# A change to a kernel

A Trainium2 kernel in Tile. Each change is traced through the code before it is run; then its result is given, and at the end why.

## The inputs

From the reference program:

~~~python
D_MODEL = 1024
BATCH = 1
SEQ = 2048
DEPTH = 1
DEC_BATCH = 1
DEC_SEQ = 256
PAST_LEN = 128
HEAD_DIM = D_MODEL // 16
N_HEADS = 8
N_KV_HEADS = 2
GQA_GROUP = N_HEADS // N_KV_HEADS
WINDOW = 128
BLOCK = 128
N_FOURIER_GROUPS = 4
FOURIER_GROUP_WIDTH = D_MODEL // 16
N_MEM = 256
N_MEM_HEADS = 4
ATTN_WIDTH = N_HEADS * HEAD_DIM
KV_WIDTH = N_KV_HEADS * HEAD_DIM
FOURIER_WIDTH = N_FOURIER_GROUPS * FOURIER_GROUP_WIDTH
MEM_WIDTH = N_MEM_HEADS * HEAD_DIM
MIX_WIDTH = ATTN_WIDTH + FOURIER_WIDTH + MEM_WIDTH
IN_WIDTH = ATTN_WIDTH + 2 * KV_WIDTH + FOURIER_WIDTH + MEM_WIDTH
D_FF = 4 * D_MODEL
EPS = 1e-6
NEG_INF = -1e30
kernel_name = "hymba_style_window_gqa_fnet_memory_encoder"
_drawn_inputs = setup_inputs
def setup_inputs(seed: int = 0) -> dict:
    key = jax.random.key(seed)
    ks = jax.random.split(key, 16)
    f32 = jnp.float32
    def gain(k, shape):
        return 1.0 + 0.02 * jax.random.normal(k, shape, f32)
    return {
        'x_prompt': jax.random.normal(ks[0], (BATCH, SEQ, D_MODEL), f32),
        'x_sample': jax.random.normal(ks[1], (DEC_BATCH, DEC_SEQ, D_MODEL), f32),
        'mem_prompt': jax.random.normal(ks[2], (BATCH, N_MEM, D_MODEL), f32),
        'mem_sample': jax.random.normal(ks[3], (DEC_BATCH, N_MEM, D_MODEL), f32),
        'g_mix': gain(ks[4], (DEPTH, D_MODEL)),
        'w_in': jax.random.normal(ks[5], (DEPTH, D_MODEL, IN_WIDTH), f32) * D_MODEL ** -0.5,
        'g_mem': gain(ks[6], (DEPTH, D_MODEL)),
        'w_mem_kv': jax.random.normal(ks[7], (DEPTH, D_MODEL, 2 * MEM_WIDTH), f32) * D_MODEL ** -0.5,
        'sinks': 0.5 * jax.random.normal(ks[8], (DEPTH, N_HEADS), f32),
        'g_grp': gain(ks[9], (DEPTH, MIX_WIDTH)),
        'w_out': jax.random.normal(ks[10], (DEPTH, MIX_WIDTH, D_MODEL), f32) * MIX_WIDTH ** -0.5,
        'g_ffn': gain(ks[11], (DEPTH, D_MODEL)),
        'w_ff1': jax.random.normal(ks[12], (DEPTH, D_MODEL, D_FF), f32) * D_MODEL ** -0.5,
        'w_ff2': jax.random.normal(ks[13], (DEPTH, D_FF, D_MODEL), f32) * D_FF ** -0.5,
        'g_final': gain(ks[14], (D_MODEL,)),
    }
def setup_inputs(seed=0):
    import zlib
    import numpy as np
    out = dict(_drawn_inputs(seed))
    spreads = {}
    factors = {'g_mix': 2.911,
     'g_mem': 4.924,
     'sinks': 36.392,
     'g_grp': 3.672,
     'g_ffn': 3.72,
     'g_final': 8.228}
    for name, (base, spread) in spreads.items():
        noise = np.random.default_rng([zlib.crc32(name.encode()), seed]).standard_normal(out[name].shape)
        drawn = base * np.exp(spread * noise) if base else spread * noise
        out[name] = __import__('jax').numpy.asarray(drawn.astype(out[name].dtype))
    for name, factor in factors.items():
        out[name] = (out[name] * factor).astype(out[name].dtype)
    return out
~~~

## The kernel

This version passes the check below. Parts that the changes do not touch are left out, as marked.

~~~python
from contextlib import ExitStack
import numpy as np
import concourse.bass as bass
import concourse.tile as tile
from concourse import mybir
from concourse._compat import with_exitstack
F32 = mybir.dt.float32
F32R = mybir.dt.float32r
BF16 = mybir.dt.bfloat16
AF = mybir.ActivationFunctionType
ALU = mybir.AluOpType
AX = mybir.AxisListType
PSUM = bass.MemoryType.PSUM
DRAM = bass.MemoryType.DRAM
P = 128
D = 1024
KT = D // P
S0, S1 = 2048, 256
T = S0 + S1
NB0, NB1 = S0 // P, S1 // P
NBLK = NB0 + NB1
NH, NMH, HD = 8, 4, 64
NQ = NH + NMH
INW = 1280
# ... lines 25 to 27 left out
BIG = 1e30
CH = 768
NCH = T // CH
CT = CH // P
# ... lines 32 to 38 left out
def _tables():
    ident = np.eye(P, dtype=np.float32)
# ... lines 41 to 44 left out
    bias = np.where(dist[:, None, :] <= P, slopes[None, :, None] * dist[:, None, :], np.float32(BIG))
    bias = np.ascontiguousarray(bias.astype(np.float32))
# ... lines 47 to 69 left out
def _channel_order():
    lo, mid, hi = [], [], []
# ... lines 72 to 80 left out
def trunk(ctx, tc, x, mem, w_in, w_mem, w_out, w1, w2, g_mix, g_mem, g_grp, g_ffn,
          g_final, sinks, ident_d, bias_d, cdft_d, seq_d, flip_d, y):
    nc = tc.nc
    pe, act, dve, pool, sp = nc.tensor, nc.scalar, nc.vector, nc.gpsimd, nc.sync
    def mm(out, lhsT, rhs, start, stop):
        pe.matmul(out, lhsT, rhs, start=start, stop=stop)
    def hi_of(out, src, scale=1.0):
        act.activation(out, src, AF.Copy, scale=scale)
    def lo_of(out, src, hi, eng=None):
        (eng or dve).tensor_tensor(out=out, in0=src, in1=hi.bitcast(F32), op=ALU.subtract)
    cpool = ctx.enter_context(tc.tile_pool(name="consts", bufs=1))
    dpool = ctx.enter_context(tc.tile_pool(name="scratch", bufs=1, space=DRAM))
    ident = cpool.tile([P, P], F32, name="ident")
# ... lines 94 to 96 left out
    Qd = dpool.tile([NBLK, P, NQ, P], F32R, name="Qd")
    Kd = dpool.tile([P, 2, 2, T], F32R, name="Kd")
    Vd = dpool.tile([NBLK, P, 2, 2, HD], F32R, name="Vd")
    Kmd = dpool.tile([2, P, NMH, 2, 2 * P], F32R, name="Kmd")
    Vmd = dpool.tile([2, P, 2, NMH, 2, HD], F32R, name="Vmd")
    Yd0 = dpool.tile([S0, 2 * P], F32, name="Yd0")
    Yd1 = dpool.tile([S1, 2 * P], F32, name="Yd1")
    X2d = dpool.tile([T, D], F32, name="X2d")
# ... lines 105 to 116 stand in the diff
        def norm_transposed(src, gbc, name):
            xs = []
# ... lines 119 to 125 stand in the diff
                dve.scalar_tensor_tensor(out=xt, in0=xt, scalar=st, in1=gbc, op0=ALU.mult, op1=ALU.mult)
                xs.append(xt)
            hh, hl = [], []
            for kp in range(KT // 2):
                ps = pst.tile([P, 2, 2, P], F32, tag="t", name=f"tp_{name}_{kp}")
                for j in range(2):
                    for i in range(2):
                        k = 2 * kp + j
# ... lines 134 to 142 left out
        def proj_T(ps, wh, wl, hh, hl):
            for k in range(KT):
                mm(ps, wh(k), hh[k], k == 0, False)
                mm(ps, wh(k), hl[k], False, False)
                mm(ps, wl(k), hh[k], False, k == KT - 1)
        def proj_N(ps, wh, wl, hh, hl, i):
            t = slice(i * P, (i + 1) * P)
            for k in range(KT):
                mm(ps, hh[k][:, t], wh(k), k == 0, False)
                mm(ps, hh[k][:, t], wl(k), False, False)
                mm(ps, hl[k][:, t], wh(k), False, k == KT - 1)
# ... lines 154 to 156 left out
        for kq in range(2):
            wm.append([fpool.tile([P, 4, 512], F32R, tag="F8", bufs=5, name=f"wm{c}_{kq}") for c in "hl"])
# ... lines 159 to 173 left out
        for r in range(2):
            if r == 1:
                memT.append(norm_transposed(mem[256:512, :], gmem, "m1"))
            hh, hl = memT[r]
# ... lines 178 to 192 left out
            psv = ps.rearrange("p i (h d) -> p i h d", h=NMH)
# ... lines 194 to 196 left out
        for k in range(KT):
            wh = apool.tile([P, INW], F32R, name=f"winh_{k}")
            wl = apool.tile([P, INW], F32R, name=f"winl_{k}")
            for a, b in ((0, 640), (640, 1280)):
                s = stage4k(f"wins_{k}_{a}")
                sp.dma_start(s[:, 0:b - a], w_in[k * P:(k + 1) * P, a:b])
                hi_of(wh[:, a:b], s[:, 0:b - a])
                lo_of(wl[:, a:b], s[:, 0:b - a], wh[:, a:b])
# ... lines 205 to 226 stand in the diff
                    pg = psg.tile([P, 2, 2, P], F32, tag="g", name=f"pg_{g}")
                    for i in range(2):
                        for m in range(2):
                            t = slice(i * P, (i + 1) * P)
# ... lines 231 to 238 stand in the diff
                    lo_of(kt[:, 1], ps[:, 0], kt[:, 0])
                    for dup in range(2):
                        for kv in range(2):
# ... lines 242 to 248 stand in the diff
                                 vt.rearrange("p b v l d -> p b (v l d)").bitcast(F32))
                else:
                    q = apool.tile([P, 2, 2, 2, P], F32R, tag="Qs", bufs=2, name=f"q_{g}_{mp}")
                    qv = q.rearrange("p b j e t -> p e j b t")
                    pv = ps.rearrange("p j (b t) -> p j b t", b=2)
                    for e in range(2):
                        a = slice(e * HD, (e + 1) * HD)
                        o = slice((1 - e) * HD, (2 - e) * HD)
                        for j in range(2):
                            act.activation(qv[a, e, j], pv[a, j], AF.Copy, scale=-0.125)
                            dve.scalar_tensor_tensor(out=qv[o, e, j], in0=pv[a, j], scalar=-0.125,
                                                     in1=qv[a, e, j].bitcast(F32), op0=ALU.mult, op1=ALU.subtract)
                    h0 = {0: 0, 1: 4, 4: 8}[mp]
                    sp.dma_start(Qd[2 * g:2 * g + 2, :, h0:h0 + 4].rearrange("b p h t -> p b (h t)").bitcast(F32),
                                 q.rearrange("p b j e t -> p b (j e t)").bitcast(F32))
        for g in range(8):
            group(g)
        flip = fpool.tile([P, P], F32, name="flip")
# ... lines 267 to 277 stand in the diff
            seq = fpool.tile([P, 2, 2, P], F32R, tag="seq", bufs=2, name=f"seq_{ti}")
            pool.dma_start(seq, seq_d[ti])
            Mh = fpool.tile([P, 2, 2, P], F32R, tag="Mh", bufs=2, name=f"Mh_{ti}")
            Ml = fpool.tile([P, 2, 2, P], F32R, tag="Ml", bufs=2, name=f"Ml_{ti}")
            po = psg.tile([P, 2, P], F32, tag="g", name=f"po_{ti}")
            if M2 is not None:
                M = M1
# ... lines 285 to 298 left out
            yr = fpool.tile([P, 256], F32, tag="yr", bufs=2, name=f"yr_{ti}")
            qs = fpool.tile([P, 2, 62], F32, tag="qs", bufs=1, name=f"qs_{ti}")
            act.activation(qs, po[:, :, 66:128], AF.Copy)
            sub(yr[:, 0:124].rearrange("p (m c) -> p m c", m=2), po[:, :, 0:62], qs)
            add(yr[:, 132:256].rearrange("p (m c) -> p m c", m=2), po[:, :, 0:62], qs)
            act.activation(yr[:, 124:132].rearrange("p (m c) -> p m c", m=2), po[:, :, 62:66], AF.Copy)
            st = fpool.tile([P, 1], F32, tag="fst", bufs=2, name=f"fst_{ti}")
# ... lines 306 to 330 stand in the diff
        fg = f8("ffg")
        for j in range(1, 4):
            sub(fg[:, j - 1], o[:, j], o[:, 8 - j])
            add(fg[:, j + 2], o[:, j], o[:, 8 - j])
        f = lambda j: fg[:, j - 1]
        gg = lambda j: fg[:, j + 2]
        a = lambda j: ab[:, j]
# ... lines 338 to 347 left out
        p_, q_, pi_, qi_, r_, s_, ri_, si_ = (w[:, i] for i in range(8))
# ... lines 349 to 358 left out
        A, B = slice(0, 66), slice(66, 128)
        def pair(t1, re, ni_pos, ni_neg):
# ... lines 361 to 383 left out
        bneg = fpool.tile([P, 2 * P], F32, name="bneg")
        dve.tensor_scalar(out=bneg, in0=b(2), scalar1=-1.0, scalar2=0.0, op0=ALU.mult, op1=ALU.add)
        pair(2, lin(v[:, 4], C2, b(0), PL), lin(v[:, 5], C2, b(2), PL), lin(v[:, 5], -C2, bneg, PL))
        pair(6, lin(v[:, 4], -C2, b(0), PL), lin(v[:, 5], C2, bneg, PL), lin(v[:, 5], -C2, b(2), PL))
        z1 = fpool.tile([P, 2, 2 * P], F32, tag="M", bufs=2, name="z1")
        add(z1[:, 0], X1[:, 0], X1[:, 1])
        sub(z1[:, 1], X1[:, 0], X1[:, 1])
# ... lines 391 to 402 stand in the diff
        sp.dma_start(nsink, sinks.partition_broadcast(P))
# ... lines 404 to 434 stand in the diff
            sp.dma_start(km.bitcast(F32), Kmd[r].bitcast(F32))
# ... lines 436 to 523 stand in the diff
                                     op0=ALU.mult, op1=ALU.mult)
        def stage_e(B):
# ... lines 526 to 559 stand in the diff
                try:
                    next(feed[0])
# ... lines 562 to 625 stand in the diff
            return xs
        def transpose_tile(XT, xs, c, i):
            for g in range(2):
                t = ps_t.tile([P, 4, P], F32, tag="t", name=f"tf_{c}_{i}_{g}")
                for j in range(4):
                    pe.transpose(t[:, j], xs[:, (4 * g + j) * P:(4 * g + j + 1) * P], ident)
                h = XT[0][:, 4 * g:4 * g + 4, i * P:(i + 1) * P]
                l = XT[1][:, 4 * g:4 * g + 4, i * P:(i + 1) * P]
                hi_of(h, t)
# ... lines 635 to 641 stand in the diff
                    yield from transpose_tile(XT, xs, c, i)
            return XT, gen()
        GF = 2
        def ffn1(c, XT, f):
# ... lines 646 to 652 stand in the diff
                ns = slice(n * half, (n + 1) * half)
                for k in range(KT):
                    mm(ps, hv[:, k], XT[0][:, k, ns], k == 0, False)
# ... lines 656 to 665 stand in the diff
            return (hh, hl) + w
        def ffn2(c, acc, j, parts, side):
            for i in range(CT):
                ts_ = slice(i * P, (i + 1) * P)
                for n in range(2):
                    ns = slice(n * 512, (n + 1) * 512)
                    ps = ps_y.tile([P, 512], F32, tag="y", name=f"y_{c}_{j}_{i}_{n}")
                    last = len(parts) - 1
                    for q, (hh, hl, wh, wl) in enumerate(parts):
                        mm(ps, hh[:, ts_], wh[:, ns], q == 0, False)
                        mm(ps, hh[:, ts_], wl[:, ns], False, False)
                        mm(ps, hl[:, ts_], wh[:, ns], False, q == last)
                    if j == 0:
                        dve.tensor_copy(acc[i][:, ns], ps)
                    else:
                        add(acc[i][:, ns], acc[i][:, ns], ps)
                    if side is not None:
                        next(side, None)
                if j == NF // GF - 1:
# ... lines 685 to 694 stand in the diff
            sp.dma_start(y[r0:r0 + P, :], at)
        XT, g = make_xt(0)
# ... lines 697 to 703 stand in the diff
                parts = [ffn1(c, XT, j * GF + q) for q in range(GF)]
                if j == NF // GF - 1 and c + 1 < NCH:
                    XTn, side = make_xt(c + 1)
                if prev is not None:
                    ffn2(c, acc, j - 1, prev, side)
                prev = parts
            ffn2(c, acc, NF // GF - 1, prev, side)
            if c + 1 < NCH:
# ... lines 712 to 717 stand in the diff
    v = {n: np.asarray(a) for n, a in inputs.items()}
    order = _channel_order()
    rows = np.concatenate([np.arange(512), 512 + order, np.arange(768, 1024)])
    ident, bias, cdft, seq = _tables()
    feeds = [
        ("x", np.concatenate([v["x_prompt"][0], v["x_sample"][0]], axis=0)),
        ("mem", np.concatenate([v["mem_prompt"][0], v["mem_sample"][0]], axis=0)),
# ... lines 725 to 743 left out
    for name, a in feeds:
        a = np.ascontiguousarray(a)
        arrays[f"in_{name}_dram"] = a
        args.append(nc.dram_tensor(f"in_{name}_dram", a.shape, mybir.dt.from_np(a.dtype), kind="ExternalInput").ap())
# ... lines 748 to 753 left out
~~~

## The check

Each version is built for the chip and then run in the instruction-level simulator with its race detector on. The run must end, and the outputs must be finite and agree with the reference within bounds. A version can fail by a data race, a semaphore race, a deadlock, NaN or inf, wrong values, a read of memory that it has not written, or a refusal by the build. The simulator fills memory that was never written with NaN and refuses most reads of bytes that still belong to an earlier tile. Tile gives a tile its slot at its first write; tiles of one tag take their slots in the order in which the code first writes them, while other ready work may be reordered; a deadlock over slots is found when the kernel is built.

## Change 1, to the kernel above

~~~diff
--- before.py
+++ after.py
@@ -105,12 +105,16 @@
     def rstd_of(st, width):
         pool.tensor_scalar(out=st, in0=st, scalar1=1.0 / width, scalar2=EPS, op0=ALU.mult, op1=ALU.add)
         pool.tensor_tensor(out=st, in0=st, in1=mhalf[:, 0:1], op=ALU.pow)
-    with ExitStack() as ph:
-        fpool = ph.enter_context(tc.tile_pool(name="four", bufs=1))
-        apool = ph.enter_context(tc.tile_pool(name="inproj", bufs=1))
-        pst = ph.enter_context(tc.tile_pool(name="ps_t", bufs=2, space=PSUM))
-        psm = ph.enter_context(tc.tile_pool(name="ps_m", bufs=4, space=PSUM))
-        psg = ph.enter_context(tc.tile_pool(name="ps_g", bufs=2, space=PSUM))
+    def region(stack, side, name, bufs=1, space=None):
+        kw = {} if space is None else {"space": space}
+        return stack.enter_context(tc.tile_pool(name=name, bufs=bufs, side=side, reuse_waits="tile", **kw))
+    left, right = ExitStack(), ExitStack()
+    if True:
+        fpool = region(left, "left", "four")
+        psg = region(left, "left", "ps_g", 2, PSUM)
+        apool = region(right, "right", "inproj")
+        pst = region(right, "right", "ps_t", 2, PSUM)
+        psm = region(right, "right", "ps_m", 4, PSUM)
         cdft = apool.tile([P, 2, P], F32R, name="cdft")
         def stage4k(name):
             return apool.tile([P, D], F32, tag="x", bufs=4, name=name)
@@ -119,7 +123,7 @@
             for i in range(2):
                 xt = stage4k(f"x_{name}_{i}")
                 sp.dma_start(xt, src[i * P:(i + 1) * P, :])
-                jk = apool.tile([P, D], BF16, tag="junk", bufs=1, name=f"jk_{name}_{i}")
+                jk = apool.tile([P, D], BF16, tag="Ks", bufs=1, name=f"jk_{name}_{i}")
                 st = apool.tile([P, 1], F32, tag="st", bufs=4, name=f"st_{name}_{i}")
                 act.activation(jk, xt, AF.Square, accum_out=st)
                 rstd_of(st, D)
@@ -205,22 +209,28 @@
             win.append((wh, wl))
         def winc(c, lo, hi):
             return lambda k: win[k][c][:, lo:hi]
-        X = [fpool.tile([P, 8, 2 * P], F32, tag="F8", bufs=5, name=f"X{i}") for i in range(2)]
+        def f8(name):
+            return fpool.tile([P, 8, 2 * P], F32, tag="F8", bufs=5, name=name)
+        TT = dve.tensor_tensor
+        def add(o, a, b):
+            TT(out=o, in0=a, in1=b, op=ALU.add)
+        def sub(o, a, b):
+            TT(out=o, in0=a, in1=b, op=ALU.subtract)
+        X = f8("X")
+        fe, fo = f8("fe"), f8("fo")
         X1 = fpool.tile([P, 2, 2 * P], F32, name="X1")
         def group(g):
             hh, hl = norm_transposed(x[g * 256:(g + 1) * 256, :], gmix, f"x{g}")
             cs = slice(g * 256, (g + 1) * 256)
             for mp in (3, 2, 0, 1, 4):
                 ps = psm.tile([P, 2, 256], F32, tag="m", name=f"pj_{g}_{mp}")
-                if mp == 2:
-                    proj_T(ps[:, 0], winc(0, 512, 640), winc(1, 512, 640), hh, hl)
-                    for i in range(2):
-                        proj_N(ps[:, 1, i * P:(i + 1) * P], winc(0, 640, 768), winc(1, 640, 768), hh, hl, i)
-                else:
+                if True:
                     for j in range(2):
                         m = 2 * mp + j
                         proj_T(ps[:, j], winc(0, m * P, (m + 1) * P), winc(1, m * P, (m + 1) * P), hh, hl)
                 if mp == 3:
+                    if g >= 4:
+                        xg = X1 if g == 8 else fpool.tile([P, 2, 2 * P], F32, tag="xg", bufs=1, name=f"xg_{g}")
                     u = [apool.tile([P, 2, 256], F32R, tag=f"u{c}", bufs=1, name=f"u{c}_{g}") for c in "hl"]
                     hi_of(u[0], ps)
                     lo_of(u[1], ps, u[0])
@@ -231,8 +241,12 @@
                             mm(pg[:, i, m], u[0][:, m, t], cdft[:, 0], True, False)
                             mm(pg[:, i, m], u[0][:, m, t], cdft[:, 1], False, False)
                             mm(pg[:, i, m], u[1][:, m, t], cdft[:, 0], False, True)
-                    dst = X[g // 4][:, (g % 4) * 2:(g % 4) * 2 + 2] if g < 8 else X1
+                    dst = X[:, g * 2:g * 2 + 2] if g < 4 else xg
                     act.activation(dst, pg.rearrange("p i m c -> p i (m c)"), AF.Copy)
+                    if 4 <= g < 8:
+                        js = slice(2 * (g - 4), 2 * (g - 4) + 2)
+                        add(fe[:, js], X[:, js], dst)
+                        sub(fo[:, js], X[:, js], dst)
                 elif mp == 2:
                     kt = apool.tile([P, 2, 256], F32R, tag="Ks", bufs=1, name=f"ks_{g}")
                     hi_of(kt[:, 0], ps[:, 0])
@@ -242,7 +256,12 @@
                             sp.dma_start(Kd[dup * HD:(dup + 1) * HD, kv, :, cs].bitcast(F32),
                                          kt[kv * HD:(kv + 1) * HD].bitcast(F32))
                     vt = apool.tile([P, 2, 2, 2, HD], F32R, tag="Vs", bufs=1, name=f"vs_{g}")
-                    psv = ps[:, 1].rearrange("p (i v d) -> p i v d", i=2, v=2)
+                    vT = apool.tile([P, 256], F32, tag="vT", bufs=1, name=f"vT_{g}")
+                    act.activation(vT, ps[:, 1], AF.Copy)
+                    pv = pst.tile([P, 2, P], F32, tag="t", name=f"pv_{g}")
+                    for i in range(2):
+                        pe.transpose(pv[:, i], vT[:, i * P:(i + 1) * P], ident)
+                    psv = pv.rearrange("p i (v d) -> p i v d", v=2)
                     hi_of(vt[:, :, :, 0], psv)
                     lo_of(vt[:, :, :, 1], psv, vt[:, :, :, 0])
                     sp.dma_start(Vd[2 * g:2 * g + 2].rearrange("b p v l d -> p b (v l d)").bitcast(F32),
@@ -267,11 +286,6 @@
         sp.dma_start(flip, flip_d)
         ggf = fpool.tile([P, 256], F32, name="ggf")
         sp.dma_start(ggf, g_grp[512:768].partition_broadcast(P))
-        TT = dve.tensor_tensor
-        def add(o, a, b):
-            TT(out=o, in0=a, in1=b, op=ALU.add)
-        def sub(o, a, b):
-            TT(out=o, in0=a, in1=b, op=ALU.subtract)
         def axpy(o, a, c, b, op):
             dve.scalar_tensor_tensor(out=o, in0=a, scalar=c, in1=b, op0=ALU.mult, op1=op)
         def emit_tile(ti, M1, M2, outs):
@@ -306,25 +320,21 @@
             jk = fpool.tile([P, 256], BF16, tag="fjk", bufs=1, name=f"fjk_{ti}")
             act.activation(jk, yr, AF.Square, accum_out=st)
             rstd_of(st, 256)
-            yn = fpool.tile([P, 256], F32, tag="yn", bufs=3, name=f"yn_{ti}")
+            yn = fpool.tile([P, 256], F32, tag="yn", bufs=2, name=f"yn_{ti}")
             dve.scalar_tensor_tensor(out=yn, in0=yr, scalar=st, in1=ggf, op0=ALU.mult, op1=ALU.mult)
             sp.dma_start(outs[0], yn)
             if len(outs) > 1:
-                ym = fpool.tile([P, 256], F32, tag="yn", bufs=3, name=f"ym_{ti}")
+                ym = fpool.tile([P, 256], F32, tag="yn", bufs=2, name=f"ym_{ti}")
                 for a, b, n in ((0, 132, 124), (124, 124, 8), (132, 0, 124)):
                     dve.scalar_tensor_tensor(out=ym[:, a:a + n], in0=yr[:, b:b + n], scalar=st,
                                              in1=ggf[:, a:a + n], op0=ALU.mult, op1=ALU.mult)
                 pr = psg.tile([P, 256], F32, tag="g", name=f"pr_{ti}")
                 pe.matmul(pr, flip, ym, start=True, stop=True)
-                yf = fpool.tile([P, 256], F32, tag="yn", bufs=3, name=f"yf_{ti}")
+                yf = fpool.tile([P, 256], F32, tag="yn", bufs=2, name=f"yf_{ti}")
                 act.activation(yf, pr, AF.Copy)
                 sp.dma_start(outs[1], yf)
-        def f8(name):
-            return fpool.tile([P, 8, 2 * P], F32, tag="F8", bufs=5, name=name)
-        e, o = f8("fe"), f8("fo")
-        add(e, X[0], X[1])
-        sub(o, X[0], X[1])
         group(8)
+        e, o = fe, fo
         ab = f8("fab")
         add(ab[:, 0:4], e[:, 0:4], e[:, 4:8])
         sub(ab[:, 4:8], e[:, 0:4], e[:, 4:8])
@@ -391,12 +401,12 @@
         Yv1 = Yd1.rearrange("(t r) c -> r t c", r=2)
         for t1 in range(2):
             emit_tile(9 + t1, z1[:, t1], None, [Yv1[t1]])
-    with ExitStack() as ph:
-        bp = ph.enter_context(tc.tile_pool(name="mix", bufs=1))
-        ps_s = ph.enter_context(tc.tile_pool(name="ps_s", bufs=2, space=PSUM))
-        ps_t = ph.enter_context(tc.tile_pool(name="ps_tt", bufs=2, space=PSUM))
-        ps_o = ph.enter_context(tc.tile_pool(name="ps_o", bufs=2, space=PSUM))
-        ps_p = ph.enter_context(tc.tile_pool(name="ps_p", bufs=2, space=PSUM))
+    right.close()
+    if True:
+        bp = region(right, "right", "mix")
+        ps_s = region(right, "right", "ps_s", 2, PSUM)
+        ps_t = region(right, "right", "ps_tt", 2, PSUM)
+        ps_o = region(right, "right", "ps_o", 2, PSUM)
         bias = bp.tile([P, NH, 3 * P], F32, name="bias")
         sp.dma_start(bias, bias_d)
         nsink = bp.tile([P, NH], F32, name="nsink")
@@ -404,31 +414,27 @@
         dve.tensor_scalar(out=nsink, in0=nsink, scalar1=-1.0, scalar2=0.0, op0=ALU.mult, op1=ALU.add)
         ggrp = bp.tile([P, D], F32, name="ggrp")
         sp.dma_start(ggrp, g_grp.partition_broadcast(P))
-        so = []
-        for h in range(NH):
-            s = bp.tile([P, 386], F32, name=f"so{h}")
-            dve.tensor_copy(s[:, 0:1], nsink[:, h:h + 1])
-            dve.tensor_copy(s[:, 385:386], nsink[:, h:h + 1])
-            so.append(s)
-        def load_block(b):
-            first, last = b in (0, NB0), b in (NB0 - 1, NBLK - 1)
-            k0 = b if first else b - 1
-            nk = 3 - first - last
-            q = bp.tile([P, NQ, P], F32R, tag="q", bufs=2, name=f"qb_{b}")
-            sp.dma_start(q.bitcast(F32), Qd[b].bitcast(F32))
-            kk = bp.tile([P, 2, 2, 3 * P], F32R, tag="kk", bufs=2, name=f"kb_{b}")
-            sp.dma_start(kk[:, :, :, 0:nk * P].bitcast(F32), Kd[:, :, :, k0 * P:(k0 + nk) * P].bitcast(F32))
-            vv = bp.tile([P, 3, 2, 2, HD], F32R, tag="vv", bufs=2, name=f"vb_{b}")
-            sp.dma_start(vv[:, 0:nk].rearrange("p b v l d -> p b (v l d)").bitcast(F32),
-                         Vd[k0:k0 + nk].rearrange("b p v l d -> p b (v l d)").bitcast(F32))
-            yt = bp.tile([P, D], F32, tag="y", bufs=2, name=f"y_{b}")
-            r = b >= NB0
-            src = Yd1[(b - NB0) * P:(b - NB0 + 1) * P] if r else Yd0[b * P:(b + 1) * P]
-            sp.dma_start(yt[:, 512:768], src)
-            xt = bp.tile([P, D], F32, tag="xr", bufs=3, name=f"xr_{b}")
-            sp.dma_start(xt, x[b * P:(b + 1) * P, :])
-            stt = bp.tile([P, 32], F32, tag="stats", bufs=3, name=f"stats_{b}")
-            return dict(b=b, c0=P if first else 0, nk=nk, q=q, k=kk, v=vv, y=yt, x=xt, st=stt)
+        def load_pair(b0):
+            r = b0 >= NB0
+            first = b0 in (0, NB0)
+            last = b0 + 2 in (NB0, NBLK)
+            ka, kz = b0 - (not first), b0 + 2 + (not last)
+            nk = kz - ka
+            kk = bp.tile([P, 2, 2, 4 * P], F32R, tag="kk", bufs=2, name=f"kb_{b0}")
+            sp.dma_start(kk[:, :, :, 0:nk * P].bitcast(F32), Kd[:, :, :, ka * P:kz * P].bitcast(F32))
+            vv = bp.tile([P, 4, 2, 2, HD], F32R, tag="vv", bufs=2, name=f"vb_{b0}")
+            pair = []
+            for b in (b0, b0 + 1):
+                q = bp.tile([P, NQ, P], F32R, tag="q", bufs=3, name=f"qb_{b}")
+                sp.dma_start(q.bitcast(F32), Qd[b].bitcast(F32))
+                if b == b0:
+                    sp.dma_start(vv[:, 0:nk].rearrange("p b v l d -> p b (v l d)").bitcast(F32),
+                                 Vd[ka:kz].rearrange("b p v l d -> p b (v l d)").bitcast(F32))
+                lo = max(b - 1, ka)
+                hi = min(b + 2, kz)
+                stt = bp.tile([P, 40], F32, tag="stats", bufs=4, name=f"stats_{b}")
+                pair.append(dict(b=b, r=r, j0=lo - ka, nk=hi - lo, c0=(lo - b + 1) * P, q=q, k=kk, v=vv, st=stt))
+            return pair
         memkv = {}
         def load_mem(r):
             km = bp.tile([P, NMH, 2, 2 * P], F32R, tag="km", bufs=1, name=f"km_{r}")
@@ -436,88 +442,130 @@
             vm = bp.tile([P, 2, NMH, 2, HD], F32R, tag="vm", bufs=1, name=f"vm_{r}")
             sp.dma_start(vm.bitcast(F32), Vmd[r].bitcast(F32))
             memkv[r] = (km, vm)
-        wo = []
-        def load_wo(k):
-            wh = bp.tile([P, D], F32R, name=f"woh_{k}")
-            wl = bp.tile([P, D], F32R, name=f"wol_{k}")
-            s = bp.tile([P, D], F32, tag="xr", bufs=3, name=f"wos_{k}")
-            sp.dma_start(s, w_out[k * P:(k + 1) * P, :])
-            hi_of(wh, s)
-            lo_of(wl, s, wh, pool)
-            wo.append((wh, wl))
-        def stage_a(B, u):
+        def ptile(name):
+            return bp.tile([P, 512], F32, tag="p", bufs=4, name=name)
+        def pt_tile(name):
+            return bp.tile([P, 4, P], F32R, tag="pt", bufs=14, name=name)
+        def a_win(B, u):
+            b, st, n, c0 = B["b"], B["st"], B["nk"] * P, B["c0"]
+            s = ps_s.tile([P, 3 * P], F32, tag="s", name=f"s_{b}_{u}")
+            ks = slice(B["j0"] * P, B["j0"] * P + n)
+            for l in range(2):
+                mm(s[:, 0:n], B["q"][:, u], B["k"][:, u // 4, l, ks], l == 0, l == 1)
+            p = ptile(f"p_{b}_{u}")
+            dve.tensor_tensor_reduce(out=p[:, 0:n], in0=s[:, 0:n], in1=bias[:, u, c0:c0 + n],
+                                     scale=1.0, scalar=nsink[:, u:u + 1], op0=ALU.add, op1=ALU.min,
+                                     accum_out=st[:, u:u + 1])
+            act.activation(p[:, 0:n], p[:, 0:n], AF.Exp, bias=st[:, u:u + 1], scale=-1.0,
+                           accum_out=st[:, 12 + u:13 + u])
+            return p
+        def a_mem(pair, h):
+            b0 = pair[0]["b"]
+            km, _ = memkv[pair[0]["r"]]
+            s = ps_s.tile([P, 2, 256], F32, tag="s", name=f"sm_{b0}_{h}")
+            p = ptile(f"pm_{b0}_{h}")
+            for i, B in enumerate(pair):
+                for l in range(2):
+                    mm(s[:, i], B["q"][:, NH + h], km[:, h, l], l == 0, l == 1)
+            for i, B in enumerate(pair):
+                st, o = B["st"], NH + h
+                dve.tensor_reduce(out=st[:, o:o + 1], in_=s[:, i], axis=AX.X, op=ALU.min)
+                act.activation(p[:, i * 256:(i + 1) * 256], s[:, i], AF.Exp, bias=st[:, o:o + 1], scale=-1.0,
+                               accum_out=st[:, 12 + o:13 + o])
+            return p
+        def b_win(B, u, p):
+            b, nk = B["b"], B["nk"]
+            t = ps_t.tile([P, 4, P], F32, tag="t", name=f"t_{b}_{u}")
+            for j in range(nk):
+                pe.transpose(t[:, j], p[:, j * P:(j + 1) * P], ident)
+            if u % 4 == 0:
+                B["pt"] = [bp.tile([P, 3, 4, P], F32R, tag=f"pt{c}", bufs=2, name=f"pt{c}_{b}_{u}") for c in "hl"]
+            h, l = (x[:, 0:nk, u % 4] for x in B["pt"])
+            hi_of(h, t[:, 0:nk])
+            lo_of(l, t[:, 0:nk], h)
+        def b_mem(pair, h, p):
+            b0 = pair[0]["b"]
+            t = ps_t.tile([P, 2, 2, P], F32, tag="t", name=f"tm_{b0}_{h}")
+            for j in range(2):
+                for i in range(2):
+                    pe.transpose(t[:, j, i], p[:, i * 256 + j * P:i * 256 + (j + 1) * P], ident)
+            mh = bp.tile([P, 2, 256], F32R, tag="pmh", bufs=2, name=f"pmh_{b0}_{h}")
+            ml = bp.tile([P, 2, 256], F32R, tag="pml", bufs=2, name=f"pml_{b0}_{h}")
+            tv = t.rearrange("p j i t -> p j (i t)")
+            hi_of(mh, tv)
+            lo_of(ml, tv, mh)
+            return mh, ml
+        def evac_o(po, name):
+            ot = bp.tile([P, 4, P], F32, tag="ot", bufs=2, name=name)
+            act.activation(ot, po, AF.Copy)
+            return ot
+        def combine(B, heads, srcs, name):
+            st, yt = B["st"], B["y"]
+            po = ps_o.tile([P, 4, 2, HD], F32, tag="o", name=name)
+            for i, src in enumerate(srcs):
+                pe.transpose(po[:, i].rearrange("p l d -> p (l d)"), src, ident)
+            ol = bp.tile([P, 4, HD], F32, tag="ol", bufs=2, name=f"l{name}")
+            act.activation(ol, po[:, :, 1], AF.Copy)
+            c0 = heads * HD if heads < NH else 768
+            ys = yt[:, c0:c0 + 256].rearrange("p (h d) -> p h d", d=HD)
+            TT(out=ol, in0=po[:, :, 0], in1=ol, op=ALU.add)
+            TT(out=ys, in0=ol, in1=st[:, 12 + heads:16 + heads].unsqueeze(2).to_broadcast([P, 4, HD]), op=ALU.mult)
+        def recip(B, a, n):
+            st = B["st"]
+            dve.reciprocal(out=st[:, 12 + a:12 + a + n], in_=st[:, 12 + a:12 + a + n])
+        def c_win(B, kv):
             b, st = B["b"], B["st"]
-            if u < NH:
-                n = B["nk"] * P
-                s = ps_s.tile([P, 3 * P], F32, tag="s", name=f"s_{b}_{u}")
-                for l in range(2):
-                    mm(s[:, 0:n], B["q"][:, u], B["k"][:, u // 4, l, 0:n], l == 0, l == 1)
-                c0 = B["c0"]
-                dve.tensor_tensor_reduce(out=so[u][:, 1 + c0:1 + c0 + n], in0=s[:, 0:n], in1=bias[:, u, c0:c0 + n],
-                                         scale=1.0, scalar=nsink[:, u:u + 1], op0=ALU.add, op1=ALU.min,
-                                         accum_out=st[:, u:u + 1])
-                p = bp.tile([P, 512], F32, tag="p", bufs=4, name=f"p_{b}_{u}")
-                a = (0, 1 + n) if (c0 == 0 and n < 384) else (1 + c0, 386)
-                act.activation(p[:, a[0]:a[1]], so[u][:, a[0]:a[1]], AF.Exp, bias=st[:, u:u + 1], scale=-1.0,
-                               accum_out=st[:, 12 + u:13 + u])
-                return p[:, 1 + c0:1 + c0 + n]
-            c = u - NH
-            km, _ = memkv[b >= NB0]
-            s = ps_s.tile([P, 2, 256], F32, tag="s", name=f"s_{b}_{u}")
-            for i in range(2):
-                for l in range(2):
-                    mm(s[:, i], B["q"][:, NH + 2 * c + i], km[:, 2 * c + i, l], l == 0, l == 1)
-            o = NH + 2 * c
-            dve.tensor_reduce(out=st[:, o:o + 2], in_=s, axis=AX.X, op=ALU.min)
-            p = bp.tile([P, 512], F32, tag="p", bufs=4, name=f"p_{b}_{u}")
-            for i in range(2):
-                act.activation(p[:, i * 256:(i + 1) * 256], s[:, i], AF.Exp, bias=st[:, o + i:o + i + 1], scale=-1.0,
-                               accum_out=st[:, 12 + o + i:13 + o + i])
-            return p
-        def stage_b(B, u, p):
-            n = p.shape[1]
-            t = ps_t.tile([P, 512], F32, tag="t", name=f"t_{B['b']}_{u}")
-            for j in range(n // P):
-                pe.transpose(t[:, j * P:(j + 1) * P], p[:, j * P:(j + 1) * P], ident)
-            h = bp.tile([P, 512], F32R, tag="pth", bufs=3, name=f"pth_{B['b']}_{u}")
-            l = bp.tile([P, 512], F32R, tag="ptl", bufs=3, name=f"ptl_{B['b']}_{u}")
-            hi_of(h[:, 0:n], t[:, 0:n])
-            lo_of(l[:, 0:n], t[:, 0:n], h[:, 0:n])
-            return h, l
-        def stage_c(B, u, h, l):
+            h, l = B["pt"]
+            po = ps_o.tile([P, 4, P], F32, tag="o", name=f"ot_{b}_{kv}")
+            pf = po.rearrange("p h t -> p (h t)")
+            nk = B["nk"]
+            for j in range(nk):
+                w = B["v"][:, B["j0"] + j, kv].rearrange("p l d -> p (l d)")
+                mm(pf, w, h[:, j].rearrange("p h t -> p (h t)"), j == 0, False)
+                mm(pf, w, l[:, j].rearrange("p h t -> p (h t)"), False, j == nk - 1)
+            ot = evac_o(po, f"ots_{b}_{kv}")
+            es = slice(28 + 4 * kv, 32 + 4 * kv)
+            hs = slice(4 * kv, 4 * kv + 4)
+            sub(st[:, es], st[:, hs], nsink[:, hs])
+            act.activation(st[:, es], st[:, es], AF.Exp)
+            add(st[:, 12 + 4 * kv:16 + 4 * kv], st[:, 12 + 4 * kv:16 + 4 * kv], st[:, es])
+            recip(B, 4 * kv, 4)
+            if kv == 0:
+                ytile(B)
+            return lambda: combine(B, 4 * kv, [ot[:, i] for i in range(4)], f"o_{b}_{kv}")
+        def ytile(B):
+            if "y" in B:
+                return
             b = B["b"]
-            if u == 0:
-                B["o"] = ps_o.tile([P, NH, HD], F32, tag="o", name=f"o_{b}")
-            if u == NH:
-                B["om"] = ps_o.tile([P, NMH, HD], F32, tag="o", name=f"om_{b}")
-            if u < NH:
-                nj = B["nk"]
-                v = lambda j, c: B["v"][:, j, u // 4, c]
-                todo = [(B["o"][:, u], 0, v)]
-            else:
-                nj = 2
-                vm = memkv[b >= NB0][1]
-                todo = []
-                for i in range(2):
-                    hd = 2 * (u - NH) + i
-                    todo.append((B["om"][:, hd], 2 * i, lambda j, c, hd=hd: vm[:, j, hd, c]))
-            for out, j0, v in todo:
-                for j in range(nj):
-                    cs = slice((j0 + j) * P, (j0 + j + 1) * P)
-                    mm(out, h[:, cs], v(j, 0), j == 0, False)
-                    mm(out, h[:, cs], v(j, 1), False, False)
-                    mm(out, l[:, cs], v(j, 0), False, j == nj - 1)
-            if u == NH - 1:
-                finish(B, 0, NH, "o", 0, 512, 24)
-            if u == NH + 1:
-                finish(B, NH, NMH, "om", 768, 256, 25)
-        def finish(B, h0, nh, key, c0, w, si):
-            b, st, yt = B["b"], B["st"], B["y"]
-            dve.reciprocal(out=st[:, 12 + h0:12 + h0 + nh], in_=st[:, 12 + h0:12 + h0 + nh])
-            ys = yt[:, c0:c0 + w]
-            TT(out=ys.rearrange("p (h d) -> p h d", d=HD), in0=B[key],
-               in1=st[:, 12 + h0:12 + h0 + nh].unsqueeze(2).to_broadcast([P, nh, HD]), op=ALU.mult)
-            jk = bp.tile([P, 512], BF16, tag="jk", bufs=1, name=f"jk_{b}_{h0}")
+            B["y"] = bp.tile([P, D], F32, tag="y", bufs=3, name=f"y_{b}")
+            src = Yd1[(b - NB0) * P:(b - NB0 + 1) * P] if B["r"] else Yd0[b * P:(b + 1) * P]
+            sp.dma_start(B["y"][:, 512:768], src)
+        def c_mem(pair, h, mh, ml):
+            b0 = pair[0]["b"]
+            vm = memkv[pair[0]["r"]][1]
+            if h % 2 == 0:
+                pair[0]["mo"] = ps_o.tile([P, 2, 256], F32, tag="o", name=f"otm_{b0}_{h}")
+            po = pair[0]["mo"]
+            for j in range(2):
+                w = vm[:, j, h].rearrange("p l d -> p (l d)")
+                mm(po[:, h % 2], w, mh[:, j], j == 0, False)
+                mm(po[:, h % 2], w, ml[:, j], False, j == 1)
+            if h % 2 == 1:
+                pair[0].setdefault("ot", []).append(evac_o(po.rearrange("p a (b t) -> p (a b) t", b=2), f"otms_{b0}_{h}"))
+            if h < 3:
+                return None
+            ots = pair[0]["ot"]
+            def fin():
+                for i, B in enumerate(pair):
+                    ytile(B)
+                    recip(B, NH, NMH)
+                    combine(B, NH, [ots[g // 2][:, (g % 2) * 2 + i] for g in range(4)], f"om_{B['b']}")
+                    normalise(B, 768, 256, 25)
+            return fin
+        def normalise(B, c0, w, si):
+            b, st = B["b"], B["st"]
+            ys = B["y"][:, c0:c0 + w]
+            jk = bp.tile([P, 512], BF16, tag="jk", bufs=1, name=f"jk_{b}_{si}")
             act.activation(jk[:, 0:w], ys, AF.Square, accum_out=st[:, si:si + 1])
             rstd_of(st[:, si:si + 1], w)
             dve.scalar_tensor_tensor(out=ys, in0=ys, scalar=st[:, si:si + 1], in1=ggrp[:, c0:c0 + w],
@@ -526,34 +574,46 @@
             b = B["b"]
             B["yT"] = []
             for g in range(2):
-                t = ps_t.tile([P, 512], F32, tag="t", name=f"ty_{b}_{g}")
+                t = ps_t.tile([P, 4, P], F32, tag="t", name=f"ty_{b}_{g}")
                 for j in range(4):
-                    pe.transpose(t[:, j * P:(j + 1) * P], B["y"][:, (4 * g + j) * P:(4 * g + j + 1) * P], ident)
-                h = bp.tile([P, 512], F32R, tag="yth", bufs=3, name=f"yth_{b}_{g}")
-                l = bp.tile([P, 512], F32R, tag="ytl", bufs=3, name=f"ytl_{b}_{g}")
+                    pe.transpose(t[:, j], B["y"][:, (4 * g + j) * P:(4 * g + j + 1) * P], ident)
+                h = bp.tile([P, 4, P], F32R, tag="yth", bufs=3, name=f"yth_{b}_{g}")
+                l = bp.tile([P, 4, P], F32R, tag="ytl", bufs=3, name=f"ytl_{b}_{g}")
                 hi_of(h, t)
                 lo_of(l, t, h)
                 B["yT"].append((h, l))
+        wo = []
+        wctx = {}
+        def open_out():
+            left.close()
+            wp = region(left, "left", "wout")
+            wctx["ps"] = region(left, "left", "ps_p", 2, PSUM)
+            for k in range(KT):
+                wh = wp.tile([P, D], F32R, name=f"woh_{k}")
+                wl = wp.tile([P, D], F32R, name=f"wol_{k}")
+                s = bp.tile([P, D], F32, tag="xr", bufs=2, name=f"wos_{k}")
+                sp.dma_start(s, w_out[k * P:(k + 1) * P, :])
+                hi_of(wh, s)
+                lo_of(wl, s, wh, pool)
+                wo.append((wh, wl))
         def outproj(B):
             b = B["b"]
+            xt = bp.tile([P, D], F32, tag="xr", bufs=2, name=f"xr_{b}")
+            sp.dma_start(xt, x[b * P:(b + 1) * P, :])
             for n in range(2):
-                ps = ps_p.tile([P, 512], F32, tag="p", name=f"op_{b}_{n}")
+                ps = wctx["ps"].tile([P, 512], F32, tag="p", name=f"op_{b}_{n}")
                 ns = slice(n * 512, (n + 1) * 512)
                 for k in range(KT):
                     h, l = B["yT"][k // 4]
-                    cs = slice((k % 4) * P, (k % 4 + 1) * P)
                     wh, wl = wo[k]
-                    mm(ps, h[:, cs], wh[:, ns], k == 0, False)
+                    mm(ps, h[:, k % 4], wh[:, ns], k == 0, False)
                     yield
-                    mm(ps, h[:, cs], wl[:, ns], False, False)
+                    mm(ps, h[:, k % 4], wl[:, ns], False, False)
                     yield
-                    mm(ps, l[:, cs], wh[:, ns], False, k == KT - 1)
+                    mm(ps, l[:, k % 4], wh[:, ns], False, k == KT - 1)
                     yield
-                add(B["x"][:, ns], B["x"][:, ns], ps)
-            sp.dma_start(X2d[b * P:(b + 1) * P, :], B["x"])
-        NU = NH + 2
-        blocks = {}
-        pend_a, pend_b = {}, {}
+                add(xt[:, ns], xt[:, ns], ps)
+            sp.dma_start(X2d[b * P:(b + 1) * P, :], xt)
         feed = []
         def drain(n):
             while n > 0 and feed:
@@ -562,64 +622,87 @@
                     n -= 1
                 except StopIteration:
                     feed.pop(0)
-        order = list(range(NBLK))
-        total = NBLK * NU
+        units = []
+        for b0 in range(0, NBLK, 2):
+            units += [("w", b0, 0, h) for h in range(NH)]
+            units += [("m", b0, 0, h) for h in range(NMH)]
+            units += [("w", b0, 1, h) for h in range(NH)]
+        NU = 2 * NH + NMH
+        pairs = {0: load_pair(0)}
+        load_mem(0)
+        pend_a, pend_b, later = {}, {}, {}
         LA, LB = 2, 3
-        estart = {}
-        for n in range(total + LB + 30):
-            bi, u = divmod(n, NU)
-            if n < total:
-                b = order[bi]
-                if u == 0:
-                    if bi == 0:
-                        load_mem(0)
-                    if b == NB0:
-                        load_mem(1)
-                    if bi == 0:
-                        blocks[b] = load_block(b)
-                        for k in range(KT):
-                            load_wo(k)
-                if u == 2 and bi + 1 < NBLK:
-                    blocks[order[bi + 1]] = load_block(order[bi + 1])
-                pend_a[n] = stage_a(blocks[b], u)
-            if 0 <= n - LA < total:
-                b2, u2 = divmod(n - LA, NU)
-                pend_b[n - LA] = stage_b(blocks[order[b2]], u2, pend_a.pop(n - LA))
-            if 0 <= n - LB < total:
-                b3, u3 = divmod(n - LB, NU)
-                stage_c(blocks[order[b3]], u3, *pend_b.pop(n - LB))
-                if u3 == NU - 1:
-                    estart[n + 2] = order[b3]
-            if n in estart:
-                Bk = blocks[estart.pop(n)]
-                stage_e(Bk)
-                feed.append(outproj(Bk))
-            else:
-                drain(6)
+        def at(n, f):
+            later.setdefault(n, []).append(f)
+        def done(B):
+            normalise(B, 0, 512, 24)
+        def start_out(B):
+            stage_e(B)
+            feed.append(outproj(B))
+        n = 0
+        while n < len(units) + LB or later:
+            if n < len(units):
+                kind, b0, i, h = units[n]
+                if n % NU == 2 and b0 + 2 < NBLK:
+                    pairs[b0 + 2] = load_pair(b0 + 2)
+                if kind == "m" and b0 == NB0 and h == 0:
+                    load_mem(1)
+                pend_a[n] = a_win(pairs[b0][i], h) if kind == "w" else a_mem(pairs[b0], h)
+            m = n - LA
+            if 0 <= m < len(units):
+                kind, b0, i, h = units[m]
+                if kind == "w":
+                    b_win(pairs[b0][i], h, pend_a.pop(m))
+                else:
+                    pend_b[m] = b_mem(pairs[b0], h, pend_a.pop(m))
+            m = n - LB
+            if 0 <= m < len(units):
+                kind, b0, i, h = units[m]
+                if kind == "w" and h % 4 == 3:
+                    B = pairs[b0][i]
+                    at(n + 1, c_win(B, h // 4))
+                    if h == 7:
+                        at(n + 1, lambda B=B: done(B))
+                        if i == 1:
+                            at(n + 3, lambda B=B: start_out(B))
+                if kind == "m":
+                    f = c_mem(pairs[b0], h, *pend_b.pop(m))
+                    if f:
+                        at(n + 1, f)
+                        at(n + 3, lambda B=pairs[b0][0]: start_out(B))
+            for f in later.pop(n, []):
+                f()
+            if n == 12:
+                open_out()
+            drain(6)
+            n += 1
         drain(10 ** 9)
-    with ExitStack() as ph:
-        fp = ph.enter_context(tc.tile_pool(name="ffn", bufs=1))
-        ps_t = ph.enter_context(tc.tile_pool(name="ps_ft", bufs=2, space=PSUM))
-        ps_h = ph.enter_context(tc.tile_pool(name="ps_fh", bufs=4, space=PSUM))
-        ps_y = ph.enter_context(tc.tile_pool(name="ps_fy", bufs=2, space=PSUM))
-        gffn = fp.tile([P, D], F32, name="gffn")
+    right.close()
+    left.close()
+    if True:
+        rp = region(right, "right", "ffn_r")
+        lp = region(left, "left", "ffn_l")
+        ps_t = region(right, "right", "ps_ft", 2, PSUM)
+        ps_h = region(right, "right", "ps_fh", 4, PSUM)
+        ps_y = region(left, "left", "ps_fy", 2, PSUM)
+        gffn = rp.tile([P, D], F32, name="gffn")
         sp.dma_start(gffn, g_ffn.partition_broadcast(P))
-        gfin = fp.tile([P, D], F32, name="gfin")
+        gfin = rp.tile([P, D], F32, name="gfin")
         sp.dma_start(gfin, g_final.partition_broadcast(P))
         def load_w(src, f, nm, tag, bufs):
-            s = fp.tile([P, D], F32, tag="wst", bufs=3, name=f"{nm}s_{f}")
+            s = rp.tile([P, D], F32, tag="wst", bufs=3, name=f"{nm}s_{f}")
             sp.dma_start(s, src[f])
-            h = fp.tile([P, D], F32R, tag=tag + "h", bufs=bufs, name=f"{nm}h_{f}")
-            l = fp.tile([P, D], F32R, tag=tag + "l", bufs=bufs, name=f"{nm}l_{f}")
+            h = (rp if tag == "w1" else lp).tile([P, D], F32R, tag=tag + "h", bufs=bufs, name=f"{nm}h_{f}")
+            l = (rp if tag == "w1" else lp).tile([P, D], F32R, tag=tag + "l", bufs=bufs, name=f"{nm}l_{f}")
             hi_of(h, s)
             lo_of(l, s, h, pool)
             return h, l
         def norm_tile(c, i):
             r0 = c * CH + i * P
-            xs = fp.tile([P, D], F32, tag="xs", bufs=3, name=f"xs_{c}_{i}")
+            xs = rp.tile([P, D], F32, tag="xs", bufs=3, name=f"xs_{c}_{i}")
             sp.dma_start(xs, X2d[r0:r0 + P, :])
-            jk = fp.tile([P, D], BF16, tag="fjk", bufs=1, name=f"fj_{c}_{i}")
-            st = fp.tile([P, 1], F32, tag="fst", bufs=4, name=f"fs_{c}_{i}")
+            jk = rp.tile([P, D], BF16, tag="fjk", bufs=1, name=f"fj_{c}_{i}")
+            st = rp.tile([P, 1], F32, tag="fst", bufs=4, name=f"fs_{c}_{i}")
             act.activation(jk, xs, AF.Square, accum_out=st)
             rstd_of(st, D)
             dve.scalar_tensor_tensor(out=xs, in0=xs, scalar=st, in1=gffn, op0=ALU.mult, op1=ALU.mult)
@@ -635,7 +718,7 @@
                 lo_of(l, t, h)
                 yield
         def make_xt(c):
-            XT = [fp.tile([P, KT, CH], F32R, name=f"XT{q}_{c}", tag=f"XT{q}", bufs=1) for q in "hl"]
+            XT = [rp.tile([P, KT, CH], F32R, name=f"XT{q}_{c}", tag=f"XT{q}", bufs=1) for q in "hl"]
             def gen():
                 for i in range(CT):
                     xs = norm_tile(c, i)
@@ -646,7 +729,7 @@
             h, l = load_w(w1, f, f"w1_{c}", "w1", 2)
             hv = h.rearrange("p (k m) -> p k m", k=KT)
             lv = l.rearrange("p (k m) -> p k m", k=KT)
-            r = fp.tile([P, CH], F32, tag="r", bufs=2, name=f"r_{c}_{f}")
+            r = lp.tile([P, CH], F32, tag="r", bufs=2, name=f"r_{c}_{f}")
             half = CH // 2
             for n in range(2):
                 ps = ps_h.tile([P, half], F32, tag="h", name=f"h_{c}_{f}_{n}")
@@ -656,10 +739,10 @@
                     mm(ps, hv[:, k], XT[1][:, k, ns], False, False)
                     mm(ps, lv[:, k], XT[0][:, k, ns], False, k == KT - 1)
                 act.activation(r[:, ns], ps, AF.Relu)
-            a = fp.tile([P, CH], F32, tag="a", bufs=2, name=f"a_{c}_{f}")
+            a = lp.tile([P, CH], F32, tag="a", bufs=2, name=f"a_{c}_{f}")
             dve.tensor_tensor(out=a, in0=r, in1=r, op=ALU.mult)
-            hh = fp.tile([P, CH], F32R, tag="hh", bufs=4, name=f"hh_{c}_{f}")
-            hl = fp.tile([P, CH], F32R, tag="hl", bufs=4, name=f"hl_{c}_{f}")
+            hh = lp.tile([P, CH], F32R, tag="hh", bufs=4, name=f"hh_{c}_{f}")
+            hl = lp.tile([P, CH], F32R, tag="hl", bufs=4, name=f"hl_{c}_{f}")
             hi_of(hh, a)
             lo_of(hl, a, hh)
             w = load_w(w2, f, f"w2_{c}", "w2", 4)
@@ -685,10 +768,10 @@
                     final(c, acc[i], i)
         def final(c, at, i):
             r0 = c * CH + i * P
-            xr = fp.tile([P, D], F32, tag="xs", bufs=3, name=f"xf_{c}_{i}")
+            xr = rp.tile([P, D], F32, tag="xs", bufs=3, name=f"xf_{c}_{i}")
             sp.dma_start(xr, X2d[r0:r0 + P, :])
             add(at, at, xr)
-            st = fp.tile([P, 1], F32, tag="fst", bufs=4, name=f"ff_{c}_{i}")
+            st = rp.tile([P, 1], F32, tag="fst", bufs=4, name=f"ff_{c}_{i}")
             act.activation(xr, at, AF.Square, accum_out=st)
             rstd_of(st, D)
             dve.scalar_tensor_tensor(out=at, in0=at, scalar=st, in1=gfin, op0=ALU.mult, op1=ALU.mult)
@@ -697,7 +780,7 @@
         for _ in g:
             pass
         for c in range(NCH):
-            acc = [fp.tile([P, D], F32, tag="acc", bufs=8, name=f"acc_{c}_{i}") for i in range(CT)]
+            acc = [lp.tile([P, D], F32, tag="acc", bufs=8, name=f"acc_{c}_{i}") for i in range(CT)]
             prev = None
             side = None
             for j in range(NF // GF):
@@ -712,6 +795,8 @@
                 for _ in side:
                     pass
                 XT = XTn
+        right.close()
+        left.close()
 def kernel(**inputs):
     import concourse.bacc as _bacc
     from concourse.bass_utils import run_bass_kernel_spmd as _run
~~~

### Trace

1. The hunks in order.
   - `region` opens pools with `side` and `reuse_waits="tile"`. `four` and `ps_g` go left; `inproj`, `ps_t` and `ps_m` go right.
   - `junk` moves to tag `Ks`.
   - `X` halves. `fe` and `fo` are filled by groups 4 to 7 through `xg`.
   - V is projected transposed, copied to `vT`, and transposed back into `pv`.
   - `yn` drops to 2 buffers.
   - The mixing phase becomes `mix` on the right while `four` stays open on the left.
   - `load_block` becomes `load_pair`, and `so` is removed.
   - New tags are `pth`/`ptl` at [P,3,4,P], `pmh`/`pml`, `ot` and `ol`. `y`, `q`, `kk` and `vv` grow.
   - `open_out` closes left at n == 12 and opens `wout` and `ps_p`.
   - The schedule now uses `units` and `later`.
   - The FFN pools split into left and right.

2. `junk` into `Ks`: [P,1024] BF16 is 2048 bytes and `Ks` [P,2,256] F32R is 2048 bytes. The slot holds either, and uses follow each other in code order. Closed.

3. `fe`/`fo`: group 4 writes `js` = 0:2 from X[:,0:2] and `dst`; group 7 writes 6:8 from X[:,6:8]. X[:,0:8] was written by groups 0 to 3 at `g * 2:g * 2 + 2`. All 8 entries exist before `ab` reads e. Group 8 has `xg = X1`, which is not added. The F8 ring holds four `wm` tiles and X; `fe` and `fo` take slots the memory projection has released. Closed.

4. V path: `winc(0, 640, 768)` equals m = 5, which is j = 1 for mp = 2. `ps[:,1]` holds [channel, token]. The transpose gives [token, channel], split as v, d. `pv` is F32 in PSUM, 1024 bytes, read by ScalarE and VectorE, with one PSUM input per instruction. Closed.

5. Block arithmetic in `load_pair`.
   - b0 = 0: ka = 0, kz = 3. Block 0 has j0 = 0, nk = 2, c0 = 128; block 1 has j0 = 0, nk = 3, c0 = 0.
   - b0 = 8: ka = 7, kz = 11, nk = 4. Block 9 has j0 = 1, nk = 3.
   - b0 = 14: ka = 13, kz = 16. Block 15 has j0 = 1, nk = 2, c0 = 0.
   - b0 = 16: ka = 16, kz = 18.

   All fit 4 blocks and 384 bias columns.

6. Does dropping the sink columns lose the sink? `st` is the minimum of the negated scores and `nsink`, and `exp(st - nsink)` is added to the sum before `recip`. The exponent is never positive, so even large sinks stay finite. The mathematics holds.

7. PSUM in the mix phase: `ps_s`, `ps_tt` and `ps_o` take 2 banks each, plus `ps_g` 2 and later `ps_p` 2 in its place. That makes 8 banks. Each tile is at most 2048 bytes. Closed.

8. SBUF in the mix phase, bytes per partition on the right.
   - `bias` 8*384*4 = 12288, `nsink` 32, `ggrp` 4096: 16416.
   - `kk` 2*8192 = 16384: 32800. `vv` 2*4096: 40992.
   - `q` 3*6144 = 18432: 59424. `stats` 4*160: 60064.
   - `km` 8192, `vm` 4096: 72352. `p` 4*2048: 80544.
   - `pth` and `ptl`: 3*4*128*4 = 6144, two buffers, two tags, 24576: 105120.
   - `pmh` and `pml` 8192: 113312. `ot` 4096, `ol` 2048: 119456.
   - `y` 3*4096: 131744. `jk` 1024: 132768.
   - `yth` and `ytl` 12288: 145056. `xr` 2*4096: 153248.

   `pt_tile` is never called, so its 14 buffers count for nothing.

9. `wout` on the left holds 8 pairs of [P,1024] F32R: 16*4096 = 65536. With the right side that is 218784 bytes, before `ident` (512) and the other constants. The Trainium skill's SBUF page gives 224 KiB active less 16 KiB of descriptor scratch, about 208 KiB, or 212992 bytes. The excess is 5792 bytes, and 6304 with `ident`.

10. Could a smaller left side save the earlier time, before `open_out`? `four` is still open when `mix` opens. From printed lines alone:
    - F8 5*8192 = 40960, `X1` 2048, `xg` 2048, `flip` 512, `ggf` 1024.
    - `seq`, `Mh` and `Ml` 3*4096 = 12288. `M` 4096.
    - `yr` 2048, `qs` 496, `yn` 2048, `fjk` 512, `bneg` 1024.

    These sum to 69104. With 153248 this is 222352, over 212992 by 9360. The left-out lines can only add. `reuse_waits` concerns waits on reused bytes; pools open on both sides still need disjoint bytes. Neither total can be met.

11. Does the capacity figure agree with the passing code? The old mix phase is the same kind of sum: 16416, `so` about 12.5 KB, `q` 12288, `kk` 12288, `vv` 6144, `y` 8192, `xr` 12288, `stats` 384, `km` and `vm` 12288, `wo` 65536, `p` 8192, `pth` and `ptl` 12288, `jk` 1024, `yth` and `ytl` 12288. That is near 192000, and it fits. The FFN phase is near 203000 and also fits. Nothing there contradicts 212992.

12. Schedule of `B["pt"]`. At n = 6, m = n - LA = 4 runs first: `b_win(B, 4)` meets `u % 4 == 0` and replaces `B["pt"]`. Then m = n - LB = 3 has h == 3, so `c_win(B, 0)` is called at once, as the argument of `at`. It takes `h, l = B["pt"]`, which is the new pair. Only `[:, 0:nk, 0]` of it is written, yet `h[:, j].rearrange(...)` reads all four heads. Heads 1 to 3 are unwritten bytes, in memory that earlier held `inproj` tiles. This is a second fault, certain on every schedule, because the Python names bind that way.

13. For h == 7, `c_win(B, 1)` at n = 10 follows unit 8, a memory unit that leaves `B["pt"]` alone. For i = 1, unit 19 is followed by a unit of another B. Only kv = 0 is hit.

14. The FFN split keeps the same tags and counts: `ffn_r` and `ffn_l` together equal the old total, and the banks are 2 + 4 + 2. Closed.

15. Weighing: the space excess is met while pools are placed, before anything executes. It appears at two separate moments, by at least 9360 and 5792 bytes. The unwritten `pth`/`ptl` heads would be met only if the build succeeded, as a read of memory not written. The forecast is that the build refuses for lack of SBUF, with the read of unwritten bytes as the alternative.

Verdict before the run: the build refuses it (chance of passing: 2 in 100).

### Result

The version was refused by the build.

~~~text
ValueError: Not enough space for pool "mix" with 149.65625 kb per partition, max_allocated=0 in MemoryType.SB. There was 139.75 kb per partition left
  Pool allocated at kernel.py:110
  line 835, in kernel: trunk(tc, *args, out)
~~~

## Trying a fix

Step 10 found it: its 153248 bytes are the 149.65625 kb of `mix`; 139.75 kb is what remains beside `four`, a shortfall of 10144 bytes. One buffer for each of `pth` and `ptl` returns 12288; equal lags also close step 12's early rebinding of `B["pt"]`.

~~~diff
--- before.py
+++ after.py
@@ -480,5 +480,5 @@
                 pe.transpose(t[:, j], p[:, j * P:(j + 1) * P], ident)
             if u % 4 == 0:
-                B["pt"] = [bp.tile([P, 3, 4, P], F32R, tag=f"pt{c}", bufs=2, name=f"pt{c}_{b}_{u}") for c in "hl"]
+                B["pt"] = [bp.tile([P, 3, 4, P], F32R, tag=f"pt{c}", bufs=1, name=f"pt{c}_{b}_{u}") for c in "hl"]
             h, l = (x[:, 0:nk, u % 4] for x in B["pt"])
             hi_of(h, t[:, 0:nk])
@@ -632,5 +632,5 @@
         load_mem(0)
         pend_a, pend_b, later = {}, {}, {}
-        LA, LB = 2, 3
+        LA, LB = 2, 2
         def at(n, f):
             later.setdefault(n, []).append(f)
~~~

`mix` becomes 140960 bytes, 137.65625 kb, under 139.75; with the 65536 of `wout` it likely leaves room for the constants. `c_win` for heads 0 to 3 now precedes `b_win` for head 4, so it reads four written heads, and one `pt` pair suffices without a slot cycle. The risk left is in what the refusal hid: pool reuse across the two sides and the new combine arithmetic. Chance of passing: 72 in 100.

The patched version passed the check.

The run confirms that the patched version builds and ends with right values, not run on a chip. It cures both faults: `mix` plus `wout` come to 206496 bytes, and the room for left-out constants, which the forecast guessed at, was there. It gives up the second `pth`/`ptl` buffers and the one-unit lag between transposing weights and using them. Neither hunk was tested alone.

## Why change 1 failed

Pools open together need disjoint bytes; that rule comes from the message and the code. The passing kernel was protected because `with ExitStack() as ph:` closed `four` before `mix` opened; here the first `left.close()` waits in `open_out`.

The second fault is one of Python names: a dictionary entry gives whatever tile it holds when it is read. `c_win(B, h // 4)` is evaluated as the argument of `at`, so it reads `B["pt"]` in the same pass of the loop. With `LA, LB = 2, 3` the transposes of head 4 rebind that entry earlier in that pass; with equal lags they come one pass later.

On a chip. The build refuses this version, so no program exists and nothing reaches a chip.

The trace in hindsight. The forecast was right; steps 8 and 10 decided it. One count is slightly short: step 10 leaves out the printed `fst` tag of `four` ([P,1] F32, two buffers, 8 bytes before any padding), so its sum should be 69112 and its excess 9368. The verdict does not change. Step 1 is wrong to call `pth` and `ptl` new tags: the kernel before the change has both, at [P,512] with three buffers, as step 11 counts them; the change makes their tiles larger and gives them two buffers.

Step 9's later excess was never reached in the refused version. Step 12's second fault is real in the code, but no run showed it, since the refusal came first; the patched version lacks it.

To carry over. When a change keeps one phase's pool open under the next phase's pool, add up every open pool, the constants' among them, in bytes per partition at every moment both are open, taking each tag at its largest tile times `bufs`.
